# A change to a kernel

A Trainium2 kernel in raw Bass. Each change is traced through the code before it is run; then its result is given, and at the end why.

## The inputs

From the reference program:

~~~python
D_MODEL = 1024
BATCH = 1
SEQ = 512
DEPTH = 2
N_MIXERS = 2
N_A_LAYERS = (DEPTH + 1) // 2
N_B_LAYERS = DEPTH // 2
DA_HEADS = 8
DA_HEAD_DIM = 64
DA_V_DIM = 2 * DA_HEAD_DIM
Q_BLOCK = 128
REL_BUCKETS = 32
REL_MAX_EXACT = REL_BUCKETS // 2
REL_MAX_DIST = 128
SGU_CHUNK = 128
SGU_WIDTH = D_MODEL
SGU_GROUPS = 8
SGU_GROUP_DIM = SGU_WIDTH // SGU_GROUPS
D_FF = 2816
N_MOD = 9
EPS = 1e-6
NEG_INF = -1e30
DEPTH_2 = 1
N_HGRN_LAYERS = (DEPTH_2 + N_MIXERS - 1) // N_MIXERS
N_ATTN_LAYERS = (DEPTH_2 - 1 + N_MIXERS - 1) // N_MIXERS
HGRN_HEAD_DIM = 128
HGRN_HEADS = D_MODEL // HGRN_HEAD_DIM
HGRN_CHUNK = 64
ATTN_HEADS = 16
ATTN_HEAD_DIM = D_MODEL // ATTN_HEADS
DILATED_GROUPS = ((128, 1), (512, 4), (2048, 16))
N_GROUPS = len(DILATED_GROUPS)
ATTN_BLOCK = 128
MLP_HIDDEN = 4 * D_MODEL
NORM_EPS = 1e-6
_drawn_inputs = setup_inputs
def setup_inputs(seed=0):
    out = dict(first_inputs(seed))
    for name, value in second_inputs(seed + 1).items():
        if name != "x":
            out[name + "_2"] = value
    return out
def setup_inputs(seed=0):
    import zlib
    import numpy as np
    out = dict(_drawn_inputs(seed))
    spreads = {}
    factors = {'attn_q_norm': 3.355,
     'attn_k_norm': 4.014,
     'attn_lq2': 7.506,
     'attn_lk2': 5.257,
     'sgu_ln_g': 2.996,
     'sgu_ln_b': 8.0,
     'norm_mix_2': 3.493,
     'norm_mlp_2': 11.484,
     'norm_final_2': 8.091,
     'hgrn_out_norm_2': 14.789}
    for name, (base, spread) in spreads.items():
        noise = np.random.default_rng([zlib.crc32(name.encode()), seed]).standard_normal(out[name].shape)
        drawn = base * np.exp(spread * noise) if base else spread * noise
        out[name] = __import__('jax').numpy.asarray(drawn.astype(out[name].dtype))
    for name, factor in factors.items():
        out[name] = (out[name] * factor).astype(out[name].dtype)
    return out
~~~

## The kernel

This version passes the check below. Parts that the changes do not touch are left out, as marked.

~~~python
import math
from contextlib import ExitStack
import numpy as np
import concourse.bass as bass
from concourse import mybir
F32 = mybir.dt.float32
F32R = mybir.dt.float32r
I32 = mybir.dt.int32
ACT = mybir.ActivationFunctionType
ALU = mybir.AluOpType
P = 128
D = 1024
S = 512
DB = D // P
# ... lines 15 to 19 left out
TW = 256
KB = 8
# ... lines 22 to 26 left out
HS = S // 2
# ... lines 28 to 73 left out
        self.pos, self.hi, self.lo, self.dv, self.mm, self.sv = [0], [0], [0], [0], [0], [0]
# ... lines 75 to 83 left out
class Op:
    def __init__(self, kind, wg=None, wu=None, w=None, layer=0, col=0, row=0, nb=0, kb=KB, ada=0, gate=None,
                 gain=None, shift=None, last=False, pre=None, early=0, std=None):
        self.kind, self.wg, self.wu, self.w, self.layer = kind, wg, wu, w, layer
# ... lines 88 to 115 stand in the diff
            ops.append(Op("down", w="attn_w_o", layer=0, row=0, kb=8, gate=(layer, 1), last=True, early=7))
        else:
            ops.append(Op("sgu"))
# ... lines 119 to 125 stand in the diff
    ops.append(Op("hgrn"))
    ops.append(Op("down", w="hgrn_w_out_2", layer=0, row=0, kb=8, gate=None, last=True, early=6))
    ops.append(Op("norm", gain=("vec", V_NORM2 + 8), shift=None))
    for g in range(4):
        ops.append(Op("upsq", w="mlp_w1_2", layer=0, col=g * D, nb=4, std=4 if g == 0 else 0))
# ... lines 131 to 134 left out
    down, ups = None, []
    for op, then in zip(ops, ops[1:]):
        op.then = then.kind
    for op in ops:
        op.t0, op.x0, op.n0, op.h0, op.v0, op.a0, op.c0 = t, x, n, h, v, a, c
# ... lines 140 to 153 left out
        elif op.kind == "upsq":
            t += 4
            v += 8
# ... lines 157 to 162 stand in the diff
            op.down = down
            if down is not None:
                down.pre = op.pre
# ... lines 166 to 172 left out
            t += 8
            a += 8
# ... lines 175 to 180 stand in the diff
NAT_BANKS = ((0, 1, 3, 6), (4, 5, 2, 7))
def attn_unit(u):
    return u // 6, u % 6
def attn_sequence():
    seq, later, convs, count = [], {}, [], [0]
    def after(k, step):
# ... lines 187 to 257 left out
def hgrn_sequence():
    seq, later, convs, count = [], {}, [], [0]
    def after(k, step):
# ... lines 261 to 269 left out
        kind, j = HG_TILES[u // 2]
# ... lines 271 to 326 left out
def build_program(nc, ins, out):
    ops, T = make_plan()
    with ExitStack() as ctx:
        def sb(name, shape, dt=F32):
            return ctx.enter_context(nc.sbuf_tensor(name, shape, dt))
# ... lines 332 to 334 left out
        h_hi = sb("h_hi", [P, DB * S], F32R)
        h_lo = sb("h_lo", [P, DB * S], F32R)
# ... lines 337 to 354 left out
        gain = sb("gain", [P, 2, 3, DB])
        half_gate = sb("half", [P, 2, 2, DB])
        cact = sb("cact", [P, DB])
        small = sb("small", [P, 64])
# ... lines 359 to 365 stand in the diff
        neg_lam = small[:, 4:5]
        one_lb = small[:, 8:16]
# ... lines 368 to 424 left out
        t_y22, t_y12, t_r1, t_r2 = [scr[:, c:c + 1024].rearrange("p (k t) -> p k t", k=4)
# ... lines 426 to 454 left out
        x_upd = sem("x_upd")
# ... lines 456 to 469 left out
        h_lo_s = sem("h_lo_s")
# ... lines 471 to 519 left out
        t_raw = sem("t_raw")
        t_cast = sem("t_cast")
        t_ok = sem("t_ok")
# ... lines 523 to 573 left out
        def w_at(w, t, kb, c0=0, c1=TW):
# ... lines 575 to 597 left out
        def h_quarter(h, k, half):
            return h[:].rearrange("p (k t) -> p k t", t=S)[:, 4 * k:4 * k + 4, half * HS:half * HS + HS]
        block = ctx.enter_context(nc.Block())
        @block.sync
        def _(sp):
# ... lines 603 to 611 left out
            def ada_step(s):
                layer, m = ada_block(s // 8)
                kb = s % 8
                sp.wait_ge(mod_ok, 1)
                if s >= 4:
                    sp.wait_ge(ada_ch, s - 3)
                sp.dma_start(ada_raw[:, s % 4, :], ins["ada_w"][layer][kb * P:(kb + 1) * P, m * D:(m + 1) * D])\
                  .then_inc(ada_in[s % 4], 16)
# ... lines 620 to 633 left out
            def small_rows(k0, k1):
                for name, layer, grp, r0, n in rows[k0:k1]:
                    src = ins[name] if layer is None else ins[name][layer]
                    sp.dma_start(vrow[r0:r0 + n, grp, :], src.rearrange("(r n) -> r n", n=P)).then_inc(cst_in, 16)
            first_w = ins["ada_w"][0].rearrange("(k p) n -> p k n", p=P)
            def first_a(q):
                sp.dma_start(ada_a[:, 2 * q:2 * q + 2, :], first_w[:, 2 * q:2 * q + 2, TW:4 * TW]).then_inc(ada_a_in[q], 16)
            def first_b(q):
                sp.dma_start(ada_b[q], first_w[:, 2 * q:2 * q + 2, D:2 * D]).then_inc(ada_b_in[q], 16)
            sp.dma_start(c_row, ins["c"][0].rearrange("(r n) -> r n", n=P)).then_inc(c_in, 16)
            sp.dma_start(ident[:], ins["consts"][:, 0:P]).then_inc(c_in, 16)
            sp.dma_start(ada_pe, first_w[:, :, 0:TW]).then_inc(ada_pe_in, 16)
            first_a(0)
            sp.dma_start(x_nat, ins["x"][0].rearrange("(t p) d -> p t d", p=P)).then_inc(xin, 16)
# ... lines 648 to 650 left out
            sp.wait_ge(ada_dv_ok, 3)
            first_b(1)
            small_rows(0, 9)
            sp.wait_ge(ada_dv_ok, 6)
            first_b(2)
            small_rows(9, len(rows))
            sp.wait_ge(init_p, 9)
            sp.wait_ge(sq_done, 4)
            first_b(3)
            weight(0, 0, tile_src("ffn1_wg", 0, 0, KB)[:, :, 0:TW], skip_wait=True)
            sp.wait_ge(ada_pe_ok, 1)
            weight(1, 1, tile_src("ffn1_wu", 0, 0, KB)[:, :, 0:TW], skip_wait=True)
# ... lines 663 to 669 stand in the diff
                    def pair(i):
                        weight(0, op.t0 + 2 * i, wg[:, :, bass.ds(i * TW + op.col, TW)])
                        weight(1, op.t0 + 2 * i + 1, wu[:, :, bass.ds(i * TW + op.col, TW)])
                    if not first:
# ... lines 674 to 681 stand in the diff
                            pair(i + 1)
                        for s in steps[RING - 1:]:
                            ada_step(s)
                    if first:
                        sp.wait_ge(bias_sb, 2)
                        sp.dma_start(bias_rows, b_strip).then_inc(bias_d, 16)
                elif op.kind in ("down", "upsq"):
                    kb = op.kb if op.kind == "down" else KB
                    row = op.row if op.kind == "down" else 0
                    col = op.col if op.kind == "upsq" else 0
                    w = tile_src(op.w, op.layer, row, kb)
# ... lines 693 to 703 stand in the diff
                            if op.t0 == 8:
                                sp.wait_ge(bias_d, 16)
                                for hd in range(4 * i + 2 * s, 4 * i + 2 * s + 2):
                                    src = bass.AP(tensor=bias_rows.tensor, offset=hd * STRIP, ap=[[0, P], [1, STRIP]])
                                    sp.dma_start(bias_rep[hd], src).then_inc(bias_d, 16)
                elif op.kind == "attn":
                    w = tile_src("attn_w_qkv", 0, 0, KB)
                    for i in range(12):
                        if i == 2:
                            sp.wait_ge(x_upd, op.x0)
                            sp.wait_ge(bias_d, 16 * (1 + HEADS))
                            for hd in range(HEADS):
                                src = bass.AP(tensor=bias_rep.tensor, offset=hd * P * STRIP + P - 1,
                                              ap=[[STRIP - 1, P], [1, S]])
                                sp.dma_start(at_bias[:, hd, :], src).then_inc(bias_d, 16)
                        col = (i % 3) * D + (i // 3) * TW
# ... lines 720 to 731 left out
                elif op.kind == "final":
                    for tb in range(TB):
                        sp.wait_ge(fin_a, tb + 1)
                        sp.wait_ge(fin_c, tb + 1)
                        sp.dma_start(out[0, tb * P:(tb + 1) * P, :], fin_nat[:, tb, :]).then_inc(out_d, 16)
                    sp.wait_ge(out_d, 16 * TB)
        @block.gpsimd
        def _(pool):
            for t in range(n_tiles):
                if t in tiles.seven:
# ... lines 742 to 744 left out
                    for j, n, k in ((0, 0, 0), (1, 1, 0), (2, 1, 1), (5, 0, 1)):
                        pool.wait_ge(w_hi, tiles.hi[t] + j + 1)
# ... lines 747 to 907 left out
        def _(act):
# ... lines 909 to 955 left out
            def seven_act(op, t):
# ... lines 957 to 985 left out
                else:
                    conv_half(t % 2, t + 2, 0)
                    for b in range(2):
                        seven_one(op, t, b)
# ... lines 990 to 1001 stand in the diff
                        for j in range(4):
                            cast_piece(t, j)
# ... lines 1004 to 1011 left out
            def square(n, kb, x_count, pre=None, npre=0):
                act.wait_ge(x_upd, x_count)
# ... lines 1014 to 1016 left out
                if pre is not None:
                    if kb >= 2:
                        act.wait_ge(pre_ssq_done, 5 * npre + max(1, kb - 2))
                    act.activation(pre_sq[:, kb % 2, :], blk(x, kb), ACT.Square, scale=vec[:, pre + kb:pre + kb + 1])\
                       .then_inc(pre_sq_done, 1)
            def square_half(n, kb, half, x_count, pre=None, npre=0):
                cols = slice(half * HS, half * HS + HS)
                act.wait_ge(x_upd, x_count)
                act.wait_ge(ssq_done, 9 * n + kb - 2)
                act.activation(last_square(n, kb, half), blk(x, kb)[:, cols], ACT.Square).then_inc(sq_done, 1)
                if pre is not None:
                    act.wait_ge(pre_ssq_done, 5 * npre + kb - 2)
# ... lines 1029 to 1042 left out
            def h_high(op, half, kb):
                k = 8 * half + kb
                act.wait_ge(h_t, op.h0 + k + 1)
# ... lines 1046 to 1068 left out
            for tb in range(TB):
                act.activation(x[:, tb * D:(tb + 1) * D], x_nat[:, tb, :], ACT.Square,
                               accum_out=stat[:, 8 + tb:9 + tb]).then_inc(sq_done, 1 if tb < TB - 1 else 7)
            act.wait_ge(sq_done, 10)
# ... lines 1073 to 1079 stand in the diff
                    if op.kind == "final":
                        for half in range(2):
                            if half:
                                square_half(op.n0, 7, 1, late.x0 + 10)
# ... lines 1084 to 1096 left out
                    if late is None:
                        act.wait_ge(ssum_mm, 2)
                        act.activation(ps[6][:], ps[6][:], ACT.Ln, bias=eps, scale=1.0 / D).then_inc(ln_ok, 1)
# ... lines 1100 to 1103 left out
                        for kb in range(DB):
                            act.wait_ge(h_t, op.h0 + 2 * kb + 2)
# ... lines 1106 to 1140 left out
                elif op.kind == "up":
                    for i in range(0, op.nb // 2):
                        if 2 * i >= op.std:
# ... lines 1144 to 1155 stand in the diff
                        for b in range(2):
                            if 2 * i + 2 == op.std < op.nb:
                                cast_piece(op.t0 + op.std, 4 + b)
                            act.wait_ge(v_done, 2 * i + (op.v0 + b + 3))
                            act.activation(blk(a_hi_t, 2 * i + b), ps[2 + b][:], ACT.Copy).then_inc(a_hi_s, 1)
                        if 2 * i + 2 == op.std < op.nb:
# ... lines 1162 to 1176 stand in the diff
                                act.wait_ge(v_done, 4 * i + (op.v0 + m + 3))
                                act.activation(blk(a_hi_t, 4 * i + m), ps[m][:], ACT.Copy).then_inc(a_hi_s, 1)
                            conv_at(s, nxt + s, i, 2)
                elif op.kind == "down":
                    if op.last:
                        act.preload_act_table_set("natural_log_exp_and_others")
                    for t in range(3 if op.last else 4):
                        if op.early and t == 0:
                            conv(0, nxt)
                        if op.last:
                            for b in range(2):
                                square(op.n0, 2 * t + b, op.x0 + 2 * t + b + 1, op.pre, pres)
                                if op.then == "final":
# ... lines 1190 to 1195 stand in the diff
                            if op.then == "final":
                                gained(ops[-1], kb, slice(0, HS))
                elif op.kind == "attn":
                    attn_act(act, op, conv, inverse_root)
                elif op.kind == "sgu":
                    act.wait_ge(h_lo_s, op.h0)
# ... lines 1202 to 1223 left out
        def attn_dve(dve, op, link):
            def combine(n):
# ... lines 1226 to 1229 left out
                dve.scalar_tensor_tensor(s[:, 0, 0:K], s[:, 0, 0:K], st[:, 4:5], s[:, 1, 0:K],
                                         ALU.mult, ALU.add).then_inc(at_ok, 1)
# ... lines 1232 to 1266 left out
        def hgrn_dve(dve, op, link):
# ... lines 1268 to 1275 left out
            def update(j, s):
# ... lines 1277 to 1288 left out
                low = (h - 1, h) if near else (h - 1, 0)
                up = (2 * h - 1, 0) if near else (2 * h - 1, h)
# ... lines 1291 to 1314 left out
            for step in hgrn_sequence():
# ... lines 1316 to 1345 left out
                elif step[0] == "lo":
# ... lines 1347 to 1349 left out
                    hi, lo = blk(a_hi_t, hd).bitcast(F32), blk(a_lo_t, hd)
# ... lines 1351 to 1354 left out
        def _(dve):
            links = [0]
            def link(ins_):
                links[0] += 1
                ins_.then_inc(chain, 1)
                dve.wait_ge(chain, links[0])
# ... lines 1361 to 1382 left out
            def x_half(op, kb, half):
# ... lines 1384 to 1389 left out
                if op.gate:
                    ins_ = dve.scalar_tensor_tensor(xb, acc, gate_col(op, kb), xb, ALU.mult, ALU.add)
                else:
                    ins_ = dve.tensor_tensor(xb, acc, xb, ALU.add)
# ... lines 1394 to 1405 left out
            def h_low(op, half, kb):
# ... lines 1407 to 1409 left out
                if op.shift:
                    hi = blk(h_hi, kb)[:, cols].bitcast(F32)
# ... lines 1412 to 1416 left out
            def ada_step(s):
                acc, src = ada_acc[:, (s // 8) % 4, :], ada_raw[:, s % 4, :]
                kb = s % 8
                dve.wait_ge(ada_in[s % 4], 16 * (s // 4 + 1))
                if kb == 0:
                    if s >= 32:
                        dve.wait_ge(ada_red, s // 8 - 3)
                    dve.tensor_scalar(acc, src, cact[:, kb:kb + 1], None, ALU.mult).then_inc(ada_ch, 1)
                else:
                    dve.wait_ge(ada_ch, s)
                    dve.scalar_tensor_tensor(acc, src, cact[:, kb:kb + 1], acc, ALU.mult, ALU.add).then_inc(ada_ch, 1)
                if kb == 7:
                    g = s // 8
                    k = g - next(o.groups[0] for o in ops if o.groups and g in o.groups)
                    dve.wait_ge(ada_ch, s + 1)
                    if g:
                        dve.wait_ge(ada_red, g)
                    link(dve.transpose(ada_t, acc))
                    dve.tensor_reduce(ada_r[:, 32 * k:32 * k + 32], ada_t.rearrange("p (c i) -> p c i", i=32),
                                      mybir.AxisListType.X, ALU.add).then_inc(ada_red, 1)
# ... lines 1437 to 1464 left out
            def row(acc, src, kb, done):
                if kb == 0:
                    ins_ = dve.tensor_scalar(acc, src, cact[:, kb:kb + 1], None, ALU.mult)
                else:
                    dve.wait_ge(ada_dv_ok, done)
                    ins_ = dve.scalar_tensor_tensor(acc, src, cact[:, kb:kb + 1], acc, ALU.mult, ALU.add)
# ... lines 1471 to 1535 left out
            def piece_sum(t, j):
                if j == 3:
# ... lines 1538 to 1540 left out
                    ins_ = dve.tensor_tensor(quarter_bank(6), raw_quarter(t, 1, 0), raw_quarter(t, 0, 0), ALU.subtract)
                elif j == 4:
                    ins_ = dve.tensor_tensor(quarter_bank(7), raw_quarter(t, 0, 1), quarter_bank(6), ALU.subtract)
                else:
                    ins_ = dve.tensor_tensor(quarter_bank(6), raw_quarter(t, 1, 1), quarter_bank(6), ALU.subtract)
# ... lines 1546 to 1550 left out
            def row_sum(t, s, r):
# ... lines 1552 to 1554 left out
                if r == 0:
                    dve.wait_ge(st_mm, tiles.mm[t] + 6)
                    dve.tensor_tensor(bc[:], bc[:], kept, ALU.add).then_inc(st_fin, 1)
                else:
                    dve.wait_ge(blk_mm, 2 * (t + 1))
                    dve.tensor_tensor(d[:].rearrange("p (h t) -> p h t", h=2), bcast(a[:, 0:HS], [[0, 2], [1, HS]]),
                                      kept.rearrange("p (h t) -> p h t", h=2), ALU.add).then_inc(st_fin, 1)
# ... lines 1562 to 1578 left out
            def seven_dve(op, t):
# ... lines 1580 to 1597 left out
                else:
                    row_sum(t, s, 1)
                    for b in range(2):
# ... lines 1601 to 1641 stand in the diff
                    late = op.down
                    if late is None:
                        continue
# ... lines 1645 to 1676 left out
                elif op.kind == "up":
                    for i in range(0, op.nb // 2):
# ... lines 1679 to 1683 left out
                        if 2 * i >= op.std:
                            seven_dve(op, op.t0 + 2 * i)
                            seven_dve(op, op.t0 + 2 * i + 1)
                            continue
# ... lines 1688 to 1695 stand in the diff
                            piece_low(op.t0 + op.std, 3)
                            piece_sum(op.t0 + op.std, 4)
# ... lines 1698 to 1702 left out
                        if turn:
                            piece_low(op.t0 + op.std, 4)
                            piece_sum(op.t0 + op.std, 6)
                        for b in range(2):
                            dve.wait_ge(a_hi_s, 2 * i + (op.a0 + b + 1))
                            dve.tensor_tensor(blk(a_lo_t, 2 * i + b), ps[2 + b][:],
# ... lines 1709 to 1714 stand in the diff
                    for i in range(0, 2):
                        for s in range(2):
                            if 2 * i + s >= op.std:
                                seven_dve(op, op.t0 + 2 * i + s)
                                continue
                            for m in (2 * s, 2 * s + 1):
                                dve.wait_ge(act1, 4 * i + (op.v0 + m + 1))
                                dve.tensor_tensor(ps[m][:], blk(hidden, 4 * i + m), ps[m][:], ALU.mult)\
                                   .then_inc(v_done, 1)
                                dve.wait_ge(a_hi_s, 4 * i + (op.a0 + m + 1))
# ... lines 1725 to 1731 stand in the diff
                        xb = blk(x, nb)
                        acc = ps[nb if op.early and nb < 4 else 4 + nb % 2]
                        if op.gate:
                            ins_ = dve.scalar_tensor_tensor(xb, acc[:], gate_col(op, nb), xb, ALU.mult, ALU.add)
# ... lines 1736 to 1741 stand in the diff
                            piece_sum(after.t0, 4)
                        if nb == 7 and after.std == 0:
                            piece_low(after.t0, 4)
                            piece_sum(after.t0, 6)
# ... lines 1746 to 1755 left out
                elif op.kind == "sgu":
# ... lines 1757 to 1775 left out
                    for tb in range(TB):
                        v = sg_v[:, tb, :]
                        dve.tensor_scalar(v, v, stat[:, 2 * tb:2 * tb + 1], stat[:, 12 + tb:13 + tb],
                                          ALU.subtract, ALU.mult).then_inc(sg_vn, 1)
                    for g in range(8):
# ... lines 1781 to 1783 left out
                        dve.scalar_tensor_tensor(b_s, ps[4 + g // 4][:, (g % 4) * P:(g % 4 + 1) * P], sg_b[:, g:g + 1],
                                                 b_s, ALU.mult, ALU.add).then_inc(sg_t2, 1)
                    dve.wait_ge(sg_t2, 8)
                    def low(g):
                        dve.wait_ge(a_hi_s, op.a0 + g + 1)
                        dve.tensor_tensor(blk(a_lo_t, g), sq[:, g % 2, :], blk(a_hi_t, g).bitcast(F32),
                                          ALU.subtract).then_inc(a_lo_s, 1)
# ... lines 1791 to 1809 left out
        def attn_pe(pe, op, first, unit_part, v_part, w_half):
# ... lines 1811 to 1818 left out
            for step in attn_sequence():
# ... lines 1820 to 1883 left out
                elif step[0] == "wo":
                    _, s, b, k0, k1 = step
# ... lines 1886 to 1893 left out
        def hgrn_pe(pe, op, npre, first, unit_part, v_part, w_half):
            for step in hgrn_sequence():
# ... lines 1896 to 1916 left out
                elif step[0] == "lev":
# ... lines 1918 to 1931 left out
                    if 1 <= s <= LEVELS:
# ... lines 1933 to 1935 left out
                        for n in range(4):
                            k0 = n * P
# ... lines 1938 to 1940 left out
                    elif s == LEVELS + 1:
                        if j:
                            pe.wait_ge(o_root, 8 + 2 * j)
                        for n in range(4):
                            k0 = hg_at(n // 2, 2 * (n % 2))
                            mm = pe.matmul(ps[4][:, n * P:(n + 1) * P], K[:, k0:k0 + P], Q[:, k0 + P:k0 + 2 * P],
                                           start=True, stop=True)
                    elif s == LEVELS + 2:
# ... lines 1949 to 1951 left out
                        for b in range(2):
                            for c in range(2):
                                k0, q0 = hg_at(b, c), hg_at(b, 2)
# ... lines 1955 to 1981 left out
                elif step[0] == "wo":
                    _, s, b, k0, k1 = step
# ... lines 1984 to 1992 left out
        def _(pe):
# ... lines 1994 to 2002 left out
            def unit(dst, t, b, m_hi, m_lo, kbs=KB, wait_k=None, tile=None, sums=None):
# ... lines 2004 to 2009 left out
                for kb in range(kbs):
                    if tile is not None and kb % 4 == 0:
                        w_half(tile, kb // 4)
                    last = pe.matmul(dst, w_at(w_lo_t, t, kb, b * P, (b + 1) * P), blk(m_hi, kb),
# ... lines 2014 to 2017 left out
            def unit_part(dst, t, b, m_hi, m_lo, k0, k1, kbs, tile=None):
# ... lines 2019 to 2026 left out
                for kb in range(k0, k1):
                    last = pe.matmul(dst, w_at(w_lo_t, t, kb, b * P, (b + 1) * P), blk(m_hi, kb),
                                     start=False, stop=kb == kbs - 1)
                return last
            def seven_tile(t, s, ready, clear):
                a, bc, d = seven_banks(s)
                low, high = slice(0, HS), slice(HS, S)
                pe.wait_ge(st_fin, 2 * tiles.sv[t] - 2 * (t - 1 in tiles.seven))
                for j in range(PIECES):
                    if j in (0, 1, 2, 5):
                        pe.wait_ge(w_lo, tiles.lo[t] + (2, 3, 4, 0, 0, 5)[j])
                    else:
                        pe.wait_ge(st_dv, tiles.dv[t] + SUMS[j] + 1)
                    if j < 3:
                        clear(j)
                    elif j == 3:
                        pe.wait_ge(st_snap, 4 * tiles.sv[t] + 1)
                    elif j == 4:
                        pe.wait_ge(st_snap, 4 * tiles.sv[t] + 2)
                    elif j == 6:
                        pe.wait_ge(st_snap, 4 * tiles.sv[t] + 4)
                    if j == 1 and ready:
                        pe.wait_ge(t_ok, ready)
                    dst = (a[:, low], bc[:, high], d[:, low], a[:, low], bc[:, high], bc[:, low], a[:, low])[j]
                    turned_ = {1: 0, 3: 1, 6: 2, 2: 3}
                    if j in turned_:
                        m_hi = [t_hi_t[:, turned_[j], kb] for kb in range(4)]
                        m_lo = [t_lo_t[:, turned_[j], kb] for kb in range(4)]
                    else:
                        k0, cols = {0: (0, low), 4: (4, high), 5: (4, low)}[j]
                        m_hi = [blk(h_hi, k0 + kb)[:, cols] for kb in range(4)]
                        m_lo = [blk(h_lo, k0 + kb)[:, cols] for kb in range(4)]
                    w_h, w_l = piece(w_hi_q, t, j), piece(w_lo_q, t, j)
                    for kb in range(4):
                        pe.matmul(dst, w_h[:, kb], m_hi[kb], start=j < 3 and kb == 0, stop=False, skip_group_check=True)
                        pe.matmul(dst, w_h[:, kb], m_lo[kb], start=False, stop=False, skip_group_check=True)
                    for kb in range(4):
                        mm = pe.matmul(dst, w_l[:, kb], m_hi[kb], start=False, stop=kb == 3, skip_group_check=True)
                    if j < 6:
                        mm.then_inc(st_mm, 1)
                    else:
                        mm.then_inc(blk_mm, 2)
            def v_part(dst, t, tb, tile=None):
                for kb in range(KB):
# ... lines 2071 to 2075 left out
                    last = pe.matmul(dst, h_lo[:, tok], w_at(w_hi_t, t, kb), start=False, stop=kb == KB - 1)
                return last
            def nat_unit(t, half_, banks, tile=None):
                for tb in (2 * half_, 2 * half_ + 1):
                    for kb in range(KB):
# ... lines 2081 to 2086 left out
                        last = pe.matmul(dst, h_lo[:, tok], w_at(w_hi_t, t, kb), start=False, stop=kb == KB - 1)
# ... lines 2088 to 2174 left out
            def start_units(op):
                w_half(op.t0, 0)
                for kb in range(KB):
# ... lines 2178 to 2180 left out
                    for b in range(2):
                        c0, c1 = b * P, (b + 1) * P
                        pe.matmul(ps[b][:], w_at(w_hi_t, 0, kb, c0, c1), blk(h_hi, kb), start=kb == 0, stop=False)
                        pe.matmul(ps[b][:], w_at(w_lo_t, 0, kb, c0, c1), blk(h_hi, kb), start=False, stop=False)
                    pe.wait_ge(h_lo_s, 2 * kb + 2)
# ... lines 2186 to 2211 left out
            for grp, (c0, n) in enumerate(((0, 72), (128, 72), (V_LN, V_COLS - V_LN))):
                mm = pe.transpose(ps[1][:, c0:c0 + n], vrow[0:n, grp, :], ident[0:n, 0:n])
# ... lines 2214 to 2220 stand in the diff
                    npre += op.pre is not None
                elif op.kind == "up":
                    prior, last_up = last_up, op
                    for i in range(0, op.nb // 2):
                        if 2 * i >= op.std:
                            for s in range(2):
                                def clear(j):
# ... lines 2228 to 2232 left out
                                    elif i == 0:
                                        if j:
                                            pe.wait_ge(x_upd, op.x0 + j - 2)
                                    elif j == 0:
# ... lines 2237 to 2245 stand in the diff
                            pe.wait_ge(small_in, 16 * 10)
                            pe.matmul(ps[6][0:HEADS, :], b_table, b_onehot[:, 0:S], start=True, stop=True)
                            pe.matmul(ps[5][0:HEADS, 0:P], b_table, b_onehot[:, S:STRIP], start=True, stop=True)\
# ... lines 2249 to 2251 left out
                        for s in range(2):
                            t = op.t0 + 2 * i + s
                            if norm.pre and i == 0 and s == 1 and op.col == 0:
                                pe.wait_ge(pre_root, npre)
# ... lines 2256 to 2263 left out
                            for b in range(2):
# ... lines 2265 to 2267 left out
                                    pe.wait_ge(a_lo_s, 2 * i + (op.a0 + b - 1))
                                unit(ps[2 * s + b][:], t, b, h_hi, h_lo, tile=None if b else t,
# ... lines 2270 to 2277 stand in the diff
                            if 2 * i + s >= op.std:
                                def clear(j):
# ... lines 2280 to 2282 left out
                                        pe.wait_ge(a_lo_s, op.a0 + 4 * i + j - 2)
                                    elif i == 0:
# ... lines 2285 to 2291 stand in the diff
                                pe.wait_ge(v_done, op.v0)
                                first_units(op, norm, npre - 1)
# ... lines 2294 to 2297 left out
                elif op.kind == "down":
                    a0 = op_operand(op)
                    for i in range(0, 2):
                        for s in range(2):
                            t = op.t0 + 2 * i + s
                            if op.last and i == s == 1:
                                w_half(t, 1)
                                for b in range(2):
                                    pe.wait_ge(x_upd, op.x0 + 5 + b)
# ... lines 2307 to 2327 left out
                            if i == s == 0:
                                w_half(t, 0)
                                for b in range(2):
                                    if t - 1 in tiles.seven:
                                        if last_up.kind == "up":
                                            pe.wait_ge(act1, last_up.v0 + last_up.nb - 1 + b)
# ... lines 2334 to 2421 left out
~~~

## The check

Each version is built for the chip and then run in the instruction-level simulator with its race detector on. The run must end, and the outputs must be finite and agree with the reference within bounds. A version can fail by a data race, a semaphore race, a deadlock, NaN or inf, wrong values, a read of memory that it has not written, or a refusal by the build. The simulator fills memory that was never written with NaN and refuses most reads of bytes that still belong to an earlier tile.

## Change 1, to the kernel above

~~~diff
--- before.py
+++ after.py
@@ -88,28 +88,36 @@
         self.col, self.row, self.nb, self.kb, self.ada = col, row, nb, kb, ada
         self.gate, self.gain, self.shift, self.last, self.pre = gate, gain, shift, last, pre
         self.early, self.then, self.groups, self.std = early, None, None, std
+        self.stage, self.turns = 0, False
 def ada_block(g):
     return (0, 2 + g) if g < 7 else (1, g - 7)
 def ada_steps(op, i):
     pairs = op.nb // 2
     return range(op.c0 + op.ada * i // pairs, op.c0 + op.ada * (i + 1) // pairs)
+def down_steps(op, nb):
+    per = 2 if op.last else 1
+    return range(op.c0 + min(op.ada, per * nb), op.c0 + min(op.ada, per * nb + per))
 def make_plan():
     ops = []
-    def ffn(layer, which, gate, ada, std=(8, 8, 6)):
+    def ffn(layer, which, gate, ada, std=(8, 8, 6), down_ada=0):
         k0 = 0
         for g, nb in enumerate((8, 8, 6)):
             ops.append(Op("up", wg=f"{which}_wg", wu=f"{which}_wu", layer=layer, col=k0, nb=nb,
                           ada=ada[g], std=std[g]))
             if ada[g]:
                 ops.append(Op("adafin"))
-            ops.append(Op("down", w=f"{which}_wd", layer=layer, row=k0, kb=nb, gate=(layer, gate), last=g == 2))
+            ops.append(Op("down", w=f"{which}_wd", layer=layer, row=k0, kb=nb, gate=(layer, gate), last=g == 2,
+                          ada=down_ada))
             k0 += nb * P
     def norm(layer, i):
         ops.append(Op("norm", gain=("gain", layer, i), shift=(layer, i),
                       pre=V_LN + 48 if layer == 1 and i == 0 else None))
     for layer in range(2):
         norm(layer, 0)
-        ffn(layer, "ffn1", 0, (20, 16, 12))
+        if layer == 0:
+            ffn(layer, "ffn1", 0, (24, 24, 16), down_ada=8)
+        else:
+            ffn(layer, "ffn1", 0, (16, 0, 0), (8, 0, 0))
         norm(layer, 1)
         if layer == 0:
             ops.append(Op("attn"))
@@ -119,7 +127,7 @@
             ops.append(Op("down", w="sgu_w_out", layer=0, row=0, kb=8, gate=(layer, 1), last=True))
         norm(layer, 2)
         if layer == 0:
-            ffn(layer, "ffn2", 2, (8, 16, 8))
+            ffn(layer, "ffn2", 2, (24, 0, 0), (8, 0, 0))
         else:
             ffn(layer, "ffn2", 2, (0, 0, 0), (4, 0, 0))
     ops.append(Op("norm", gain=("vec", V_NORM2), shift=None, pre=V_LN + 56))
@@ -157,6 +165,7 @@
             a += 8
         elif op.kind == "down":
             t += 4
+            c += op.ada
             x += 10 if op.last else 8
             down = op
         elif op.kind in ("norm", "final"):
@@ -175,6 +184,16 @@
         elif op.kind == "hgrn":
             t += 16
             a += 8
+    stage, before, last_std = 0, None, None
+    for op in ops:
+        if op.kind in ("up", "upsq"):
+            if op.std < op.nb:
+                if op.std or last_std:
+                    stage += 1
+                    before.turns = not op.std
+                op.stage = stage
+            last_std = op.std == op.nb
+        before = op
     return ops, t
 RING = 4
 AT_WO_EARLY = 6
@@ -359,7 +378,7 @@
         eps_ones = sb("eps_ones", [P, P])
         eps_sq = sb("eps_sq", [P, 1])
         fold = sb("fold", [P, 32])
-        ada_r = sb("ada_r", [P, 3 * 32])
+        ada_r = sb("ada_r", [P, 4 * 32])
         eps = small[:, 0:1]
         qk_gain = small[:, 1:3]
         sub_gain = small[:, 3:4]
@@ -663,7 +682,9 @@
             sp.dma_start(blk64[:], ins["consts"][:, P:2 * P]).then_inc(pat_in, 16)
             sp.dma_start(fold[:], ins["consts"][:, C_FOLD:C_FOLD + 32]).then_inc(pat_in, 16)
             for op in ops:
-                if op.kind == "up":
+                if op.kind == "norm":
+                    norm_x0 = op.x0
+                elif op.kind == "up":
                     wg = tile_src(op.wg, op.layer, 0, KB)
                     wu = tile_src(op.wu, op.layer, 0, KB)
                     first = op.t0 == 0
@@ -674,8 +695,8 @@
                         pair(0)
                     for i in range(op.nb // 2):
                         steps = ada_steps(op, i) if op.ada else ()
-                        if op.ada and op.wg == "ffn2_wg" and op.col == i == 0:
-                            sp.wait_ge(x_upd, op.x0)
+                        if op.ada and op.col == i == 0 and not first:
+                            sp.wait_ge(x_upd, norm_x0)
                         for s in steps[:RING - 1]:
                             ada_step(s)
                         if i + 1 < op.nb // 2:
@@ -693,11 +714,15 @@
                     for i in range(0, 2):
                         for s in range(2):
                             weight(s, op.t0 + 2 * i + s, w[:, :, bass.ds(i * 2 * TW + (col + s * TW), TW)], kb)
+                            if op.ada:
+                                for nb in (4 * i + 2 * s, 4 * i + 2 * s + 1):
+                                    for step in down_steps(op, nb):
+                                        ada_step(step)
                             if op.t0 == mask_t0 and s == 1:
                                 if i == 0:
                                     sp.wait_ge(sg_go, 8)
                                     sp.wait_ge(ada_red, 16)
-                                    sp.wait_ge(t_ok, 4)
+                                    sp.wait_ge(t_ok, 12)
                                 c0, c1 = (0, 4 * S) if i == 0 else (4 * S, LEVELS * S)
                                 sp.dma_start(scr[:, 8192 + c0:8192 + c1], ins["consts"][:, C_MASK + c0:C_MASK + c1])\
                                   .then_inc(mix_d, 16)
@@ -990,12 +1015,9 @@
                     for b in range(2):
                         seven_two(op, t, b)
                     conv_half(t % 2, t + 2, 1)
-            def cast_t(n):
-                act.wait_ge(t_raw, t_stage[0] + n + 1)
+            def cast_t(stage, n):
+                act.wait_ge(t_raw, 4 * (stage - 1) + n + 1)
                 act.copy(t_hi_t[:, n], (t_r1, t_r2, t_y12, t_r1)[n]).then_inc(t_cast, 1)
-                if n == 3:
-                    t_stage[0] += 4
-            t_stage = [0]
             def conv(slot, t):
                 if t in tiles.seven:
                     if t - 1 not in tiles.seven:
@@ -1073,7 +1095,7 @@
             for kb in range(DB):
                 x_block(kb)
             pres = 0
-            for op in ops:
+            for op, after in zip(ops, ops[1:] + [None]):
                 nxt = op.t0 + 2
                 if op.kind in ("norm", "final"):
                     late = op.down
@@ -1144,12 +1166,10 @@
                             seven_act(op, op.t0 + 2 * i)
                             seven_act(op, op.t0 + 2 * i + 1)
                             continue
-                        if i == 1 and 0 < op.std < op.nb:
-                            cast_t(3)
                         conv_at(0, nxt, i, 2)
                         if i == 0 and 0 < op.std < op.nb:
                             for n in range(3):
-                                cast_t(n)
+                                cast_t(op.stage, n)
                         for b in range(2):
                             act.wait_ge(blk_mm, 4 * i + (2 * (op.t0 + 1) + b + 1))
                             act.activation(blk(hidden, 4 + (2 * i + b) % 4), ps[b][:], ACT.Silu).then_inc(act1, 1)
@@ -1162,15 +1182,14 @@
                             cast_piece(op.t0 + op.std, 6)
                         else:
                             conv_at(1, nxt + 1, i, 2)
+                        if i == 0 and 0 < op.std < op.nb:
+                            cast_t(op.stage, 3)
                 elif op.kind == "upsq":
                     for i in range(0, 2):
                         for s in range(2):
                             if 2 * i + s >= op.std:
                                 seven_act(op, op.t0 + 2 * i + s)
                                 continue
-                            if i == 1:
-                                for n in (0, 1, 2) if s == 0 else (3,):
-                                    cast_t(n)
                             for m in (2 * s, 2 * s + 1):
                                 act.wait_ge(blk_mm, 4 * i + (2 * op.t0 + m + 1))
                                 act.activation(blk(hidden, 4 * i + m), ps[m][:], ACT.Relu).then_inc(act1, 1)
@@ -1190,6 +1209,9 @@
                                     gained(ops[-1], 2 * t + b, slice(0, S))
                         if not (op.early and t == 0):
                             conv(t % 2, nxt + t)
+                        if op.turns:
+                            for n in {1: (0, 1, 2), 2: (3,)}.get(t, ()):
+                                cast_t(after.stage, n)
                     if op.last:
                         for kb in (6, 7):
                             square_half(op.n0, kb, 0, op.x0 + kb + 1, op.pre, pres)
@@ -1601,41 +1623,36 @@
                         seven_mul(op, t, b)
                     for b in range(2):
                         seven_low(op, t, b)
-            def t_step(op, n):
-                def plus(dst, a, b, op_):
-                    return dve.tensor_tensor(dst, a, b, op_)
-                def both(k, half):
-                    return h_quarter(h_hi.bitcast(F32), k, half), h_quarter(h_lo.bitcast(F32), k, half)
+            def t_op(stage, k):
+                seen = 4 * (stage - 1)
+                hi = [h_quarter(h_hi.bitcast(F32), k2, half) for k2, half in ((1, 1), (0, 1), (0, 0), (1, 0))]
+                lo = [h_quarter(h_lo.bitcast(F32), k2, half) for k2, half in ((1, 1), (0, 1), (0, 0), (1, 0))]
                 def low(i, raw):
-                    dve.wait_ge(t_cast, t_stage[0] + i + 1)
+                    dve.wait_ge(t_cast, seen + i + 1)
                     dve.tensor_tensor(t_lo_t[:, i], raw, t_hi_t[:, i].bitcast(F32), ALU.subtract).then_inc(t_ok, 1)
-                if n == 0:
-                    dve.wait_ge(h_lo_s, op.h0)
-                    hi, lo = both(1, 1)
-                    link(plus(t_y22, hi, lo, ALU.add))
-                    hi, lo = both(0, 1)
-                    link(plus(t_y12, hi, lo, ALU.add))
-                    hi, lo = both(0, 0)
-                    link(plus(t_r1, t_y12, hi, ALU.subtract))
-                elif n == 1:
-                    hi, lo = both(0, 0)
-                    plus(t_r1, t_r1, lo, ALU.subtract).then_inc(t_raw, 1)
-                    dve.wait_ge(t_raw, t_stage[0] + 1)
-                    plus(t_r2, t_y22, t_r1, ALU.subtract).then_inc(t_raw, 1)
-                    plus(t_y12, t_y22, t_y12, ALU.subtract).then_inc(t_raw, 1)
-                elif n == 2:
-                    hi, lo = both(1, 0)
+                if k == 0:
+                    link(dve.tensor_tensor(t_y22, hi[0], lo[0], ALU.add))
+                elif k == 1:
+                    link(dve.tensor_tensor(t_y12, hi[1], lo[1], ALU.add))
+                elif k == 2:
+                    link(dve.tensor_tensor(t_r1, t_y12, hi[2], ALU.subtract))
+                elif k == 3:
+                    dve.tensor_tensor(t_r1, t_r1, lo[2], ALU.subtract).then_inc(t_raw, 1)
+                elif k == 4:
+                    dve.wait_ge(t_raw, seen + 1)
+                    dve.tensor_tensor(t_r2, t_y22, t_r1, ALU.subtract).then_inc(t_raw, 1)
+                elif k == 5:
+                    dve.tensor_tensor(t_y12, t_y22, t_y12, ALU.subtract).then_inc(t_raw, 1)
+                elif k == 6:
                     low(0, t_r1)
-                    dve.wait_ge(t_raw, t_stage[0] + 2)
-                    dve.wait_ge(t_ok, t_stage[0] + 1)
-                    link(plus(t_r1, hi, t_r2, ALU.subtract))
-                    plus(t_r1, t_r1, lo, ALU.add).then_inc(t_raw, 1)
+                elif k == 7:
+                    dve.wait_ge(t_raw, seen + 2)
+                    dve.wait_ge(t_ok, seen + 1)
+                    link(dve.tensor_tensor(t_r1, hi[3], t_r2, ALU.subtract))
+                elif k == 8:
+                    dve.tensor_tensor(t_r1, t_r1, lo[3], ALU.add).then_inc(t_raw, 1)
                 else:
-                    low(1, t_r2)
-                    low(2, t_y12)
-                    low(3, t_r1)
-                    t_stage[0] += 4
-            t_stage = [0]
+                    low(k - 8, (t_r2, t_y12, t_r1)[k - 9])
             pres, pre_norm = 0, None
             for op, after in zip(ops, ops[1:] + [None]):
                 if op.kind == "norm":
@@ -1688,8 +1705,9 @@
                         for s in ada_steps(op, i) if op.ada else ():
                             ada_step(s)
                         if 0 < op.std < op.nb:
-                            for n in (0, 1, 2) if i == 0 else (3,):
-                                t_step(op, n)
+                            dve.wait_ge(h_lo_s, op.h0)
+                            for k in range(6) if i == 0 else (9, 10, 11):
+                                t_op(op.stage, k)
                         turn = 2 * i + 2 == op.std < op.nb
                         if turn:
                             piece_sum(op.t0 + op.std, 3)
@@ -1709,6 +1727,9 @@
                                               blk(a_hi_t, 2 * i + b).bitcast(F32), ALU.subtract).then_inc(a_lo_s, 1)
                         if turn:
                             piece_low(op.t0 + op.std, 6)
+                        elif 0 < op.std < op.nb:
+                            for k in (6, 7, 8):
+                                t_op(op.stage, k)
                         if pre_norm and op.t0 == pre_norm.t0:
                             scale_x(pre_norm, range(3 * i, min(3 * i + 3, DB)))
                 elif op.kind == "upsq":
@@ -1725,7 +1746,6 @@
                                 dve.tensor_tensor(blk(a_lo_t, 4 * i + m), ps[m][:],
                                                   blk(a_hi_t, 4 * i + m).bitcast(F32), ALU.subtract)\
                                    .then_inc(a_lo_s, 1)
-                            t_step(op, 2 * i + s)
                 elif op.kind == "down":
                     for nb in range(6 if op.last else DB):
                         dve.wait_ge(blk_mm, 2 * op.t0 + nb + 1)
@@ -1736,6 +1756,13 @@
                         else:
                             ins_ = dve.tensor_tensor(xb, acc[:], xb, ALU.add)
                         ins_.then_inc(x_upd, 1)
+                        for step in down_steps(op, nb) if op.ada else ():
+                            ada_step(step)
+                        if op.turns:
+                            if nb == 0:
+                                dve.wait_ge(h_lo_s, op.h0)
+                            for k in ((0, 1), (2, 3), (4, 5), (6, 7, 8), (9, 10), (11,), (), ())[nb]:
+                                t_op(after.stage, k)
                         if nb == 5 and after.std == 0:
                             piece_sum(after.t0, 3)
                             piece_low(after.t0, 3)
@@ -2214,7 +2241,7 @@
             mm.then_inc(init_p, 1)
             pe.wait_ge(ada_dv_ok, 2 * KB)
             first_sums(ada_b_acc, 8, 8).then_inc(ada_mm, 1)
-            norm, npre, t_stage, last_up = None, 0, 0, None
+            norm, npre, last_up = None, 0, None
             for op in ops:
                 if op.kind == "norm":
                     norm = op
@@ -2237,9 +2264,7 @@
                                         pe.wait_ge(act1, op.v0 + 2 * i - 1)
                                     else:
                                         pe.wait_ge(act1, op.v0 + 2 * i + j - 2)
-                                if op.std == 2 * i + s:
-                                    t_stage += 4 * (op.std > 0)
-                                seven_tile(op.t0 + 2 * i + s, s, t_stage, clear)
+                                seven_tile(op.t0 + 2 * i + s, s, 4 * op.stage, clear)
                             continue
                         if op.t0 == 0 and i == 1:
                             pe.wait_ge(pat_in, 16 * 2)
@@ -2270,8 +2295,6 @@
                                      sums=op if op.ada and s == b == 1 and i == op.nb // 2 - 1 else None)
                 elif op.kind == "upsq":
                     last_up = op
-                    if op.col == D:
-                        t_stage += 4
                     for i in range(0, 2):
                         for s in range(2):
                             t = op.t0 + 2 * i + s
@@ -2285,7 +2308,7 @@
                                         pe.wait_ge(x_upd, op.x0 + j - 2)
                                     else:
                                         pe.wait_ge(a_lo_s, op.a0 + j)
-                                seven_tile(t, s, t_stage, clear)
+                                seven_tile(t, s, 4 * op.stage, clear)
                                 continue
                             if i == s == 0 and op.col == 0:
                                 w_half(t, 0)
~~~

### Trace

1. Hunks in order.
- Plan: `Op.stage`, `Op.turns`, `down_steps`; `ffn` gains `down_ada`; the ada and std tuples change; `c += op.ada` on downs; a pass numbers stages.
- `ada_r` grows from 3*32 to 4*32 columns.
- SP: `norm_x0` is kept; the `x_upd` wait applies to every non-first up with ada at col 0; ada steps are issued inside downs; the mask wait becomes `t_ok` 12.
- ACT: `cast_t(stage, n)`; in ups the fourth cast moves to the end of i=0; it leaves upsq; downs with `turns` get casts at t=1 and t=2, after `conv`.
- DVE: `t_step` becomes `t_op(stage, k)`, k=0..11, run in the up at i=0 and 1, or spread over a down's nb; `down_steps` run per nb.
- PE: `t_stage` becomes `4 * op.stage`.

2. Does the ada total still cover 16 groups? Layer 0 ffn1: 24+8+24+8+16+8 = 88. Layer 0 ffn2 adds 24, giving 112. Layer 1 ffn1 adds 16, giving 128 = 16 groups, as in the old 48+32+48. The steps finished before each adafin are 24, 56, 80, 112 and 128, so batches are groups 0-2, 3-6, 7-9, 10-13, 14-15 if a group belongs to the adafin after it; that line is left out. The largest is four, and `ada_r[:, 32 * k:32 * k + 32]` with k=3 ends at 128, the new width. Norm (0,1) needs g=1,2, norm (1,0) needs 7,8 and norm (1,2) needs 13,14; each comes from an earlier batch.

3. Can SP and DVE block over ada steps in a down? `ada_step` waits `ada_ch >= s - 3`, so step s-4 must be done. Non-last down: tile k carries steps 2k and 2k+1. Tile 2 carries 4 and 5, which wait for steps 0 and 1, run at nb 0 and 1, from tile 0. Last down: two per nb, steps 0-3 after tile 0 and 4-7 after tile 1; steps 4-7 wait for 0-3, run at nb 0 and 1 of tile 0, whose weight is already issued. DVE runs nb 0..3 for them, inside its `range(6)`. No cycle here.

4. Is `norm_x0` reachable? It is the count at the norm, after the preceding down's 10 increments, and `pair(0)` stands before the wait. Those updates need only weights already issued, so the wait clears. It also holds the new `ada_raw` writes behind the last down, whose matmuls follow the seven tiles on TensorE in program order.

5. Stage numbers. Layer 0 ffn1 has std = nb throughout, no stage. Layer 0 ffn2: first up std 8 of 8; second up std 0 with `last_std` true gives stage 1, and `before`, the first down, gets `turns = True`. Third up keeps stage 1. Layer 1 ffn1 likewise gives stage 2. Layer 1 ffn2, std 4 of 8, gives stage 3 with `turns` false. The upsq group after g=0 gives stage 4. At the mask, three stages make `t_ok` 12, against one stage and 4 formerly.

6. `t_op` in the up (stage 3, std 4). DVE at i=0 runs k=0..5, then products, then 6,7,8; at i=1 it runs 9,10,11 before `piece_sum(..., 3)`. `t_raw` rises by k=3,4,5,8: four per stage, matching `4 * (stage - 1) + n + 1`. ACT casts 0..2 at i=0 before Silu and cast 3 at the end of i=0, before `conv_at(0, nxt, 1, 2)`. k=7 overwrites `t_r1` only after `t_ok` seen+1 and, through `low(0)`, after cast 0. Both orderings hold.

7. `t_op` in a down with `turns`: first down of layer 0 ffn2, stage 1, seen 0, not last, so ACT runs t=0..3. DVE: nb 0 k=0,1; nb 1 k=2,3; nb 2 k=4,5; nb 3 k=6,7,8; nb 4 k=9,10; nb 5 k=11. ACT: t=1 does `conv(1, nxt + 1)`, then casts 0,1,2, so `t_cast` reaches 3. That conv is for tile t0+3, an ordinary tile of the down, and needs tile t0+1 finished, meaning nb 2 and 3; DVE waits for no cast before nb 3, so nb 3 gets its casts.

8. What does ACT do at t=2? The call is `conv(t % 2, nxt + t)` = conv(0, t0+4), and `cast_t(after.stage, 3)` comes only after it. The down has four tiles, so t0+4 is `after.t0`, the second up's first tile. That up has std 0, so the tile is in `tiles.seven`, and its predecessor is a down tile. `conv` therefore runs `for j in range(4): cast_piece(t, j)`, piece 3 included.

9. Where does piece 3 come from? `piece_sum(t, 3)` on DVE writes `quarter_bank(6)` as `raw_quarter(t, 1, 0)` minus `raw_quarter(t, 0, 0)`. The body of `cast_piece` is left out, yet its piece-3 source is that DVE sum: `seven_tile` waits `st_dv` for pieces 3, 4 and 6, and DVE's `piece_low(after.t0, 3)` directly follows the sum. So ACT has to stay in `cast_piece(after.t0, 3)` until that sum exists.

10. When does DVE make it? In the down loop at `if nb == 5 and after.std == 0: piece_sum(after.t0, 3)`, printed after the `if op.turns:` block of the same nb. At nb 5 that block first runs k=11, `low(3, t_r1)`, with `dve.wait_ge(t_cast, seen + 3 + 1)` = 4. `t_cast` stands at 3; the fourth increment is ACT's `cast_t(after.stage, 3)`, behind the conv of step 8.

11. Could anything break the ring? No other instruction increments `t_cast`; the up's casts need `0 < op.std < op.nb`, false for std 0. The Trainium skill's PSUM page states ScalarE and VectorE queues are strict FIFO, so ACT cannot pass the conv and DVE cannot pass the wait. DVE waits for ACT's cast 3, ACT for DVE's `piece_sum` 3. The up path of step 6 avoids this, with cast 3 ahead of its conv; the down path does not. In the old code no such DVE wait stood in the down's own loop ahead of the nb 5 sum.

12. Forecast. Ada counts, stage numbers, widths and the in-up turn hold. The down-borne turn forms a two-engine cycle at nb 5 of layer 0 ffn2's first down, on every schedule, before any output is made. A part unseen is the wait in `cast_piece`; without it piece 3 would be read unordered. A deadlock is expected.

Verdict before the run: it deadlocks (chance of passing: 8 in 100).

### Result

The version deadlocked.

~~~text
DeadlockException: Deadlock detected!
simulate(): machine quiescent with 28 timeline(s) still parked — deadlock:
  core 0 I-1262: parked on SemWait { wait: SyncWait { sync_type: semaphore, id: 102, ant_name: Some("w_hi"), wait_mode: sem_ge_imm, wait_value: Some(130), wait_reg: None }, receive_overhead_ns: 35 }
  core 0 I-14895: parked on SemWait { wait: SyncWait { sync_type: semaphore, id: 136, ant_name: Some("x_upd"), wait_mode: sem_ge_imm, wait_value: Some(51), wait_reg: None }, receive_overhead_ns: 12 }
  core 0 I-3157: parked on SemWait { wait: SyncWait { sync_type: semaphore, id: 198, ant_name: Some("st_dv"), wait_mode: sem_ge_imm, wait_value: Some(1), wait_reg: None }, receive_overhead_ns: 8 }
[cut]
~~~

## Trying a fix

Steps 8 to 11 found this fault. The st_dv wait for 1 is the missing first piece_sum; the w_hi wait for 130 is likely Pool's on piece 5 of that tile. x_upd 51 likely is TensorE's clear. The message is cut. Cast 3 must precede the conv at t=2.

~~~diff
--- before.py
+++ after.py
@@ -1211,5 +1211,5 @@
                             conv(t % 2, nxt + t)
                         if op.turns:
-                            for n in {1: (0, 1, 2), 2: (3,)}.get(t, ()):
+                            for n in range(4) if t == 1 else ():
                                 cast_t(after.stage, n)
                     if op.last:
~~~

Cast 3 now needs only t_raw seen + 4, which DVE raises at nb 3 from tile t0+1 and cast 0, both independent of the conv at t=2. Then k=11 passes at nb 5 and piece_sum follows. All four downs' turns use this one line, the upsq one included. The remaining risk is a fault hidden behind the deadlock, such as scratch overlap or a left-out wait. Chance of passing: 82 in 100.

The patched version passed the check.

The run confirms that moving cast 3 cures the cycle; the patched version was not run on a chip. ACT gives up issuing pieces 0 to 2 ahead of cast 3. "All four downs' turns" is false: three downs have `turns`, since stage 3 sets it false. "Must precede" is too strong: k=11 could instead follow `piece_sum(after.t0, 3)` (not run). The readings of `st_dv`, `w_hi` and `x_upd` rest in part on left-out lines, and the printed part of the message does not show the DVE wait on `t_cast`.

## Why change 1 failed

The rule comes from the code, with queue order from the Trainium skill's PSUM page: ScalarE and VectorE run in strict FIFO order, so a cycle forms when each engine waits for an increment that the other issues only after its own wait. Before the change the turn stood in ups and upsq, where `cast_t(3)` ran ahead of the conv that ends in `cast_piece`. A chip would hang too, because these are semaphore waits on in-order queues (not run).

The trace in hindsight. The forecast was right. Steps 8, 10 and 11 decided it, and they hold. Recounted: ada totals 24, 56, 80, 112 and 128 before the adafins; stages 1 to 4, of which 1, 2 and 4 turn in a down; `t_ok` 12 at the mask.

Step 9 rested on the left-out body of `cast_piece`. The deadlock, and its end once cast 3 was moved, support it and likely settle the doubt raised in step 12. Step 7's "needs tile t0+1 finished" and step 2's assignment of groups to batches also rest on left-out lines. The patched version passes, so the simulator met no fault in the ada counts or stage numbers.

To carry over. When steps shared by two in-order engines move into another loop, list each engine's waits and increments in issue order around the next blocking call, and check that no increment that one engine waits for sits behind a wait that only a later instruction of that same engine can satisfy.
